# A change to a kernel

A Trainium2 kernel in Tile. Each change is traced through the code before it is run; then its result is given, and at the end why.

## The inputs

From the reference program:

~~~python
D_MODEL = 1024
BATCH = 1
SEQ = 2048
DEPTH = 1
EPS = 1e-6
NEG_INF = -1e30
A_HEADS = 8
A_HEAD_DIM = 64
A_WIDTH = A_HEADS * A_HEAD_DIM
DILATED_PATTERNS = ((128, 1), (512, 4), (2048, 16))
A_BLOCK = 64
REL_BUCKETS = 32
REL_MAX_DISTANCE = 1024
B_HEADS = 8
B_Q_LORA = 256
B_KV_LORA = 128
B_QK_NOPE = 64
B_QK_ROPE = 32
B_V_DIM = 64
B_WIDTH = B_HEADS * B_V_DIM
ROPE_THETA = 10000.0
B_Q_BLOCK = 128
MIX_WIDTH = A_WIDTH + B_WIDTH
IN_PROJ_WIDTH = 3 * A_WIDTH + B_Q_LORA + B_KV_LORA + B_QK_ROPE
N_GROUPS = 4
EXPERTS_PER_GROUP = 8
N_EXPERTS = N_GROUPS * EXPERTS_PER_GROUP
TOP_K_IN_GROUP = 2
EXPERT_FF = 256
MOE_BLOCK = 128
kernel_name = "hymba_dilated_mla_hmoe_encoder"
_drawn_inputs = setup_inputs
def setup_inputs(seed: int = 0) -> dict:
    key = jax.random.key(seed)
    ks = jax.random.split(key, 24)
    f32 = jnp.float32
    nrm = lambda k, shape, fan_in: jax.random.normal(k, shape, f32) * (fan_in ** -0.5)
    gain = lambda k, shape: 1.0 + 0.02 * jax.random.normal(k, shape, f32)
    return {
        "x": jax.random.normal(ks[0], (BATCH, SEQ, D_MODEL), f32),
        "g_attn_norm": gain(ks[1], (DEPTH, D_MODEL)),
        "w_in": nrm(ks[2], (DEPTH, D_MODEL, IN_PROJ_WIDTH), D_MODEL),
        "rel_bias": 0.5 * jax.random.normal(ks[3], (REL_BUCKETS, A_HEADS), f32),
        "g_q_latent": gain(ks[4], (DEPTH, B_Q_LORA)),
        "w_q_up": nrm(ks[5], (DEPTH, B_Q_LORA, B_HEADS * (B_QK_NOPE + B_QK_ROPE)), B_Q_LORA),
        "g_kv_latent": gain(ks[6], (DEPTH, B_KV_LORA)),
        "w_kv_up": nrm(ks[7], (DEPTH, B_KV_LORA, B_HEADS * (B_QK_NOPE + B_V_DIM)), B_KV_LORA),
        "g_out_a": gain(ks[8], (DEPTH, A_WIDTH)),
        "g_out_b": gain(ks[9], (DEPTH, B_WIDTH)),
        "w_out": nrm(ks[10], (DEPTH, MIX_WIDTH, D_MODEL), MIX_WIDTH),
        "g_ffn_norm": gain(ks[11], (DEPTH, D_MODEL)),
        "w_router_group": nrm(ks[12], (DEPTH, D_MODEL, N_GROUPS), D_MODEL),
        "b_router_group": 0.01 * jax.random.normal(ks[13], (DEPTH, N_GROUPS), f32),
        "w_router_expert": nrm(ks[14], (DEPTH, D_MODEL, N_EXPERTS), D_MODEL),
        "b_router_expert": 0.01 * jax.random.normal(ks[15], (DEPTH, N_EXPERTS), f32),
        "w_gate": nrm(ks[16], (DEPTH, N_EXPERTS, D_MODEL, EXPERT_FF), D_MODEL),
        "w_up": nrm(ks[17], (DEPTH, N_EXPERTS, D_MODEL, EXPERT_FF), D_MODEL),
        "w_down": nrm(ks[18], (DEPTH, N_EXPERTS, EXPERT_FF, D_MODEL), EXPERT_FF),
        "g_final": gain(ks[19], (D_MODEL,)),
    }
def setup_inputs(seed=0):
    import zlib
    import numpy as np
    out = dict(_drawn_inputs(seed))
    spreads = {}
    factors = {'g_q_latent': 3.161,
     'g_out_a': 3.303,
     'g_out_b': 3.027,
     'g_ffn_norm': 2.773,
     'b_router_group': 5.816,
     'b_router_expert': 6.113,
     'g_final': 2.838}
    for name, (base, spread) in spreads.items():
        noise = np.random.default_rng([zlib.crc32(name.encode()), seed]).standard_normal(out[name].shape)
        drawn = base * np.exp(spread * noise) if base else spread * noise
        out[name] = __import__('jax').numpy.asarray(drawn.astype(out[name].dtype))
    for name, factor in factors.items():
        out[name] = (out[name] * factor).astype(out[name].dtype)
    return out
~~~

## The kernel

This version passes the check below. Parts that the changes do not touch are left out, as marked.

~~~python
import math
from contextlib import ExitStack
from itertools import chain
import numpy as np
import concourse.bass as bass
import concourse.tile as tile
from concourse import mybir
from concourse.ap import dram_disjoint_views
from concourse.masks import make_identity
F32 = mybir.dt.float32
F32R = mybir.dt.float32r
F16 = mybir.dt.float16
BF16 = mybir.dt.bfloat16
I32 = mybir.dt.int32
# ... lines 15 to 17 left out
PSUM = bass.MemoryType.PSUM
S, D = 2048, 1024
# ... lines 20 to 22 left out
E, FF = 32, 256
# ... lines 24 to 28 left out
class K:
    def __init__(self, tc, io, dram):
        self.tc, self.nc, self.io, self.dram = tc, tc.nc, io, dram
    def rsqrt(self, pool, out, ss, n, inv_n, name):
# ... lines 33 to 36 left out
        yi = y.bitcast(I32)
        nc.vector.tensor_single_scalar(t[:, 3].bitcast(I32), v.bitcast(I32), 1, op=ALU.logical_shift_right)
        nc.vector.tensor_scalar(yi, t[:, 3].bitcast(I32), -1.0, 1597463007.0, op0=ALU.mult, op1=ALU.add)
# ... lines 40 to 49 left out
    def consts(self, ctx):
        nc, tc, io = self.nc, self.tc, self.io
        self.cp = ctx.enter_context(tc.tile_pool(name="consts", bufs=1))
        self.ident = self.cp.tile([128, 128], F32, name="ident")
        make_identity(nc, self.ident)
        self.css = self.cp.tile([128, 2, NT], F32, name="css")
        self.vbs = self.cp.tile([128, 2], F32, name="vb_scale")
        self.RF = self.cp.tile([128, 68], F32, name="rf")
        self.idx = self.cp.tile([128, E], I32, name="eidx")
# ... lines 59 to 64 stand in the diff
        nc, tc, io, dr = self.nc, self.tc, self.io, self.dram
        x = io["x"][0].rearrange("(i c) d -> c i d", c=NT)
        w_in = io["w_in"][0].rearrange("(j p) n -> p j n", p=128)
        with ExitStack() as ctx:
            hp = ctx.enter_context(tc.tile_pool(name="hT", bufs=1))
            c3 = ExitStack()
            rawp = c3.enter_context(tc.tile_pool(name="p1raw", bufs=2, side="right"))
            sm = ctx.enter_context(tc.tile_pool(name="p1sm", bufs=2))
            ev = ctx.enter_context(tc.tile_pool(name="p1ev", bufs=2))
            hT = [hp.tile([128, 8, S], F32R, name="hT_hi"), hp.tile([128, 8, S], F32R, name="hT_lo")]
            sq = hp.tile([128, 1], F32, name="qkscale")
            nc.vector.memset(sq[0:64], 0.125)
            nc.vector.memset(sq[64:128], 1.0)
            vsc = hp.tile([128, 1], F32, name="va_scale")
            def split(hi, lo, src):
                nc.scalar.activation(hi, src, AF.Copy)
                nc.vector.tensor_sub(lo, src, hi)
# ... lines 82 to 88 left out
            PASS = ((0, 0), (0, 1), (1, 0))
            wp = ctx.enter_context(tc.tile_pool(name="p1w", bufs=1))
            pt = ctx.enter_context(tc.tile_pool(name="p1pt", bufs=2, space=PSUM))
            pm = ctx.enter_context(tc.tile_pool(name="p1pm", bufs=4, space=PSUM))
            c1, c4 = ExitStack(), ExitStack()
            cev = c4.enter_context(tc.tile_pool(name="p1cev", bufs=2, side="right"))
# ... lines 95 to 104 left out
            rope = cev.tile([128, 2, NT, 16], F32, name="rope", bufs=1)
            wraw = []
            for h in range(2):
# ... lines 108 to 110 left out
                wraw.append(rv)
            load_x(1)
            nc.scalar.dma_start(rope, io["rope"])
            def norm_x(c):
                xn = xns[c] = xp.tile([128, D], F32, name="xn", bufs=3)
                ss = sm.tile([128, 2], F32, name="ss")
                nc.scalar.activation(xn, xts[c], AF.Square, accum_out=ss[:, 0:1])
# ... lines 118 to 125 left out
            def stage_b(c):
                xn = xns.pop(c)
                for q in range(2):
                    ps = pt.tile([128, 4, 128], F32, name="pT")
                    for j in range(4):
                        nc.tensor.transpose(ps[:, j], xn[:, (4 * q + j) * 128:(4 * q + j + 1) * 128], self.ident)
                    sl = (slice(None), slice(4 * q, 4 * q + 4), slice(c * 128, c * 128 + 128))
                    nc.scalar.activation(hT[0][sl], ps, AF.Copy)
                    nc.vector.tensor_sub(hT[1][sl], ps, hT[0][sl])
            def stage_c(c):
# ... lines 136 to 142 left out
                cj = cev.tile([128, 256], BF16, name="c_junk")
                nc.scalar.activation(cj, ps[:, 0:256], AF.Square, accum_out=self.css[:, 0, c:c + 1])
                nc.scalar.activation(cj[:, 0:128], ps[:, 256:384], AF.Square, accum_out=self.css[:, 1, c:c + 1])
                cs = cev.tile([128, 416], F32, name="c_sb")
                nc.scalar.activation(cs, ps[:, :416], AF.Copy)
                t = cev.tile([128, 4, 16], F32, name="c_rope")
                x1, x2, co, si = cs[:, 384:400], cs[:, 400:416], rope[:, 0, c], rope[:, 1, c]
                for i, (u, v) in enumerate(((x1, co), (x2, si), (x1, si), (x2, co))):
                    nc.gpsimd.tensor_mul(t[:, i], u, v)
                nc.gpsimd.tensor_sub(x1, t[:, 0], t[:, 1])
                nc.gpsimd.tensor_add(x2, t[:, 2], t[:, 3])
# ... lines 154 to 159 stand in the diff
            split_c(1)
            stage_a(1)
            rs = norm_x(2)
            stage_c(0)
# ... lines 164 to 173 left out
            def split_job(i):
# ... lines 175 to 185 left out
                else:
                    for q in range(2):
                        src = r.rearrange("p (j q h n) -> p j q h n", j=8, q=2, h=2)[:, :, q]
                        dst = [t.rearrange("p (j h q n) -> p j h q n", j=8, h=2, q=2)[:, :, :, q] for t in w]
                        split(dst[0], dst[1], src)
                ws[i] = [t.rearrange("p (j n) -> p j n", j=8) for t in w]
            def vscale():
                am = sm.tile([128, 4], F32, name="vmax")
                for i in range(2):
# ... lines 195 to 200 stand in the diff
            tb = c1.enter_context(tc.tile_pool(name="p1tb", bufs=2, space=PSUM))
            tables = self.bias_tables(rawp, hT[0][:, :, 1280:2048], tb)
            vb = self.vb_scale(rawp, pt, sm)
            for c in range(NT):
# ... lines 205 to 228 left out
            vts = [ev.tile([128, 4, VW], F16, name=f"v_sb{i}", bufs=1) for i in range(2)]
            for t in vts:
                nc.vector.memset(t, 1.0)
            for i, (kind, g) in enumerate(jobs):
# ... lines 233 to 242 left out
                if kind == "v":
                    for c in range(NT):
                        ps = pm.tile([128, 512], F32, name="pm")
                        n = 0
                        for a, b in PASS:
# ... lines 248 to 253 left out
                        nc.scalar.activation(vt[:, :, 0:64], pv, AF.Copy, scale=vsc)
                        nc.vector.scalar_tensor_tensor(vt[:, :, 65:129], pv, vsc, vt[:, :, 0:64],
                                                       op0=ALU.mult, op1=ALU.subtract)
# ... lines 257 to 259 left out
                else:
                    for hh in range(2):
                        for n4 in range(4):
                            ps = pm.tile([128, 512], F32, name="pm")
                            n = 0
                            for a, b in PASS:
# ... lines 266 to 273 left out
                            nc.scalar.activation(qs[0], ps, AF.Copy, scale=sq)
                            nc.vector.scalar_tensor_tensor(qs[1], ps, sq, qs[0], op0=ALU.mult, op1=ALU.subtract)
                            for t in range(2):
                                nc.sync.dma_start(dr["qk"][2 * g + hh, t, :, n4 * 512:n4 * 512 + 512], qs[t].bitcast(F32))
    def pow2_scale(self, sm, psp, am, k, scale, inv_dram=None, inv=None):
        nc = self.nc
        m = sm.tile([128, 8], F32, name="p2")
        ps = psp.tile([128, 4, 128], F32, name="pT")
        nc.tensor.matmul(ps[:, 0, 0:2], self.ones, am[:, 0:2], start=True, stop=True)
# ... lines 283 to 285 left out
        nc.vector.tensor_mul(m[:, 6:7], am[:, 2:3], am[:, 2:3])
        nc.vector.scalar_tensor_tensor(m[:, 0:1], m[:, 0:1], k, m[:, 6:7], op0=ALU.mult, op1=ALU.mult)
        nc.vector.tensor_scalar(m[:, 1:2], m[:, 0:1], 1e-30, 1e30, op0=ALU.max, op1=ALU.min)
        mi = m.bitcast(I32)
        nc.vector.tensor_scalar(mi[:, 1:2], mi[:, 1:2], 1, None, op0=ALU.logical_shift_right)
        nc.vector.tensor_scalar(mi[:, 1:2], mi[:, 1:2], float(127 << 22), None, op0=ALU.add)
        nc.vector.tensor_single_scalar(mi[:, 2:3], mi[:, 1:2], 0x7F800000, op=ALU.bitwise_and)
        nc.vector.tensor_scalar(scale.bitcast(I32), mi[:, 2:3], -1.0, float((127 + 14 + 127) << 23),
                                op0=ALU.mult, op1=ALU.add)
        dst = mi[:, 3:4] if inv is None else inv.bitcast(I32)
# ... lines 296 to 299 left out
    def v_copies(self):
# ... lines 301 to 307 left out
        for e, i0 in enumerate((0, 6, 116, 122)):
# ... lines 309 to 317 left out
        for e, i0 in enumerate((0, 24, 80, 104)):
# ... lines 319 to 321 left out
    def vb_scale(self, pool, psp, sm):
# ... lines 323 to 327 left out
        am = self.cp.tile([128, 4], F32, name="vbmax")
        nc.vector.memset(am[:, 1:2], 0.0)
        yield
        nc.scalar.activation(j.rearrange("p (h n) -> p h n", h=8), w.rearrange("p (h n) -> p h n", h=8)[:, :, 64:128],
                             AF.Square, accum_out=am[:, 0:1])
        nc.vector.tensor_reduce(am[:, 2:3], g, axis=AX.X, op=ALU.max, apply_absolute_value=True)
        yield
        yield from self.pow2_scale(sm, psp, am, 128.0, self.vbs[:, 0:1], None, self.vbs[:, 1:2])
    def bias_tables(self, pool, hi, psp):
# ... lines 337 to 343 left out
        nc.vector.memset(rb, -1e30)
# ... lines 345 to 353 left out
        def table(src, n, dst):
            ps = psp.tile([128, 512], F32, name="pT")
            nc.tensor.matmul(ps[:8, :n], rbh, src, start=True, stop=False)
            nc.tensor.matmul(ps[:8, :n], rbl, src, start=False, stop=True)
# ... lines 358 to 368 left out
        for aa in range(4):
            src = v4[:, (3 - aa) * 96:(7 - aa) * 96]
            nc.sync.dma_start(AP(dr["r4"], aa * 3072, [[384, 8], [1, 384]]), src)
# ... lines 372 to 375 left out
    def pre3(self):
        nc, tc, dr = self.nc, self.tc, self.dram
        self.c_pre = ExitStack()
        self.pre = self.c_pre.enter_context(tc.tile_pool(name="p3pre", bufs=1, side="right"))
# ... lines 380 to 386 left out
    def pre4(self, step):
        nc, io = self.nc, self.io
        f = lambda t: t[:, 0:1536].rearrange("p (k n) -> p k n", k=2)
        if step == 0:
            self.wq = [f(self.pre.tile([128, S], F32R, name=n)) for n in ("QA16", "KA")]
            self.wqraw = f(self.pre.tile([128, S], F32R, name="KB").bitcast(F32))
            nc.sync.dma_start(self.wqraw, io["w_q_up"][0].rearrange("(k p) n -> p k n", p=128))
            nc.sync.dma_start(self.glat[:, 0:2], io["g_q_latent"][0].rearrange("(k p) -> p k", p=128))
            nc.sync.dma_start(self.glat[:, 2:3], io["g_kv_latent"].rearrange("a p -> p a"))
# ... lines 396 to 401 stand in the diff
    def pre_b(self, step):
        nc, io, dr = self.nc, self.io, self.dram
        if step == 0:
            self.raw2 = self.pre.tile([128, 8, 128], F32, name="t16")
            nc.sync.dma_start(self.raw2.rearrange("p h n -> p (h n)"), io["w_kv_up"][0])
        else:
# ... lines 408 to 410 left out
            t = self.pre.tile([128, S], F32R, name="KB").bitcast(F32)
# ... lines 412 to 414 left out
    def load_qk(self, h, pool):
        nc, dr = self.nc, self.dram
        QA = self.Qs[h, 16] = pool.tile([128, S], F32R, name="QA16")
        for t in range(2):
            nc.sync.dma_start(QA[64 * t:64 * t + 64].bitcast(F32), dr["qk"][h, t, 0:64])
        self.Ks[h] = [pool.tile([128, S], F32R, name=n) for n in ("KA", "KB")]
# ... lines 421 to 423 left out
    def phase3(self):
        nc, tc, io, dr = self.nc, self.tc, self.io, self.dram
        with ExitStack() as ctx:
            q1 = ctx.enter_context(tc.tile_pool(name="p3q", bufs=1))
            wk = ctx.enter_context(tc.tile_pool(name="p3w", bufs=3))
# ... lines 429 to 435 left out
            def perm_q(h, pat, r):
                if r == 0:
                    Qs[h, pat] = q1.tile([128, S], F32R, name=f"QA{pat}", bufs=1)
                Q, src = Qs[h, pat], Qs[h, 16]
                if pat == 1:
                    nc.scalar.activation(Q.rearrange("p (t c y) -> p t c y", c=16, y=8)[:, 4 * r:4 * r + 4],
                                         src.rearrange("p (c t y) -> p t c y", c=16, y=8)[:, 4 * r:4 * r + 4], AF.Copy)
                else:
                    nc.scalar.activation(
                        Q.rearrange("p (r t a y) -> p r t a y", r=4, t=4, a=4)[:, r],
                        src.rearrange("p (a r t y) -> p r t a y", a=4, r=4, t=4)[:, r], AF.Copy)
            def load_v(p):
                R = 8 * VW
                t = vp.tile([128, 63, 2, VW], F16, name="v")
                f = t.rearrange("p b h n -> p b (h n)")
                def ld(np_, b0, nb, src):
                    nc.sync.dma_start(f[:np_, b0:b0 + nb], AP(src, p * 2 * VW, [[R, np_], [np_ * R, nb], [1, 2 * VW]]))
# ... lines 453 to 483 left out
            SLOT = {(pat, w): n for pat in (16, 4, 1) for n, w in enumerate(w for p, ws in units if p == pat for w in ws)}
# ... lines 485 to 521 left out
            def qk(s):
                h, pat, ws = seq[s]
                Q = Qs[h, pat]
                KA, KB = Ks[h]
                ps = psS.tile([128, 512], F32, name="S")
# ... lines 527 to 535 left out
            def soft1(s):
# ... lines 537 to 542 left out
                for w in ws:
# ... lines 544 to 555 left out
                    nc.vector.tensor_tensor_reduce(
                        out, in0, tb, scale=-1.0, scalar=1e38, op0=ALU.add, op1=ALU.min,
                        accum_out=res[:, SLOT[pat, w], 65:66])
                    o += n
                d["sb"] = sb
            def soft2(s):
# ... lines 562 to 574 left out
                for i in range(nw):
                    dst = pp[:, i * n:i * n + n].rearrange("p (h a x) -> p h a x", h=2, a=na)
                    src = sb[:, i * n:i * n + n].rearrange("p (a h x) -> p h a x", h=2, a=na)
                    nc.gpsimd.tensor_sub(dst, src, res[:, s0 + i, 65:66, None, None].to_broadcast([128, 2, na, nx // 2]))
            def soft3(s):
                pp, n = state[s]["P"], state[s]["n"]
                nc.scalar.activation(pp[:, 0:n], pp[:, 0:n], AF.Exp, scale=-1.0)
            def trans(s):
# ... lines 583 to 585 left out
                hi = wk.tile([128, 4, 128], F16, name="phi", bufs=4)
                lo = wk.tile([128, 4, 128], F16, name="plo", bufs=4)
# ... lines 588 to 602 left out
                for b0, b1, nk in runs:
                    nc.scalar.activation(hi[:nk, b0:b1], ps[:nk, b0:b1], AF.Copy)
                d["T"] = (hi, lo, blocks, runs, ps)
            def low(s):
                hi, lo, _, runs, ps = state[s]["T"]
                for b0, b1, nk in runs:
                    nc.vector.tensor_sub(lo[:nk, b0:b1], ps[:nk, b0:b1], hi[:nk, b0:b1])
            def pv(s):
                h, pat, ws = seq[s]
                d = state.pop(s)
                hi, lo, blocks = d["T"][:3]
# ... lines 614 to 621 left out
                for wi, w in enumerate(ws):
                    bl = [x for x in blocks if x[0] == w]
                    o = ps[:, w0 + wi]
                    for n, (_, b, vb, nk) in enumerate(bl):
# ... lines 626 to 629 left out
                        nc.tensor.matmul(o, lo[:nk, b], V[:, 0:65], start=False, stop=last)
                if u == g1 - 1:
                    idx = SLOT[pat, units[g0][1][0]]
                    nc.scalar.activation(results(h, pat)[:, idx:idx + nw, 0:65], ps[:, :nw], AF.Copy)
# ... lines 634 to 636 left out
            for s in range(NS + 5):
# ... lines 638 to 661 left out
                if 0 <= s - 4 < NS:
                    low(s - 4)
                if 0 <= s - 5 < NS:
                    pv(s - 5)
# ... lines 666 to 691 stand in the diff
            psM = ctx.enter_context(tc.tile_pool(name="p4M", bufs=2, space=PSUM))
            psO = ctx.enter_context(tc.tile_pool(name="p4O", bufs=1, space=PSUM))
            psX = ctx.enter_context(tc.tile_pool(name="p4X", bufs=1, space=PSUM))
            mz = [pp.tile([128, 4, 97], F32, name=f"mz{i}") for i in range(2)]
# ... lines 696 to 698 left out
            def load_q(h):
                qraw[h] = self.slot(7 + h % 2, F32)[:, 0:NT * 96].rearrange("p (a b) -> p a b", a=NT)
                nc.sync.dma_start(qraw[h], dr["q"][h])
            def prep(h, i):
                d = QK[h % 2]
                n4 = i // 2
                sl = slice(512 * n4, 512 * n4 + 512)
                ps = psX.tile([128, 512], F32, name="X")
# ... lines 707 to 720 stand in the diff
                qt, kc = divmod(i, 4)
                if i == 0:
# ... lines 723 to 729 stand in the diff
                    nc.vector.tensor_reduce(mz[m % 2][:, qt, 96:97], part[m][:, qt], axis=AX.X, op=ALU.max)
            def mrow(m):
                h, n = divmod(m, 4)
# ... lines 733 to 740 stand in the diff
                h, n = divmod(m, 4)
                d = QK[h % 2]
                sl = slice(n * 512, n * 512 + 512)
                if j == 0:
                    state[s] = (psS.tile([128, 2, 512], F32, name="S"),)
# ... lines 746 to 760 stand in the diff
                nc.vector.tensor_sub(lo[:, :, 0:LV], p32[:, :, 0:LV], hi[:, :, 0:LV])
                nc.gpsimd.tensor_sub(lo[:, :, LV:512], p32[:, :, LV:512], hi[:, :, LV:512])
            def pv(s):
                m, kp = divmod(s, 8)
                h, n = divmod(m, 4)
                hi, lo, _ = state.pop(s)
# ... lines 767 to 769 left out
                for j in range(2):
                    kt = 2 * kp + j
                    V = VB[:, kt, h]
                    for qt in range(4):
                        q = slice(128 * qt, 128 * qt + 128)
                        c0 = 129 * qt
                        own = 129 if qt < 3 else 65
                        nc.tensor.matmul(o[:, c0:c0 + own], hi[:, j, q], V[:, 0:own], start=(kt == 0 and qt == 0),
# ... lines 778 to 781 left out
                        nc.tensor.matmul(o[:, c0:c0 + 65], lo[:, j, q], V[:, 0:65], start=False,
                                         stop=(kt == 15 and qt == 3), skip_group_check=True)
                if kp == 7:
                    os = wk.tile([128, 4, 129], F32, name="os", bufs=1)
                    nc.scalar.activation(os.rearrange("p a n -> p (a n)")[:, 0:452], o[:, 0:452], AF.Copy)
# ... lines 787 to 800 left out
            for s in range(NS + 2):
# ... lines 802 to 821 left out
                        preps = list(range(8))
                    self.ahead5(s - (HB - 1) * 32)
                elif s == NS:
                    lows(s - 1)
# ... lines 826 to 832 stand in the diff
        pq = ctx.enter_context(tc.tile_pool(name="p2q", bufs=2, space=PSUM))
        pv = ctx.enter_context(tc.tile_pool(name="p2v", bufs=1, space=PSUM))
        px = ctx.enter_context(tc.tile_pool(name="p2x", bufs=1, space=PSUM))
        wq = self.wq
        calls = {}
        def load_c(c):
            calls[c] = wk.tile([128, 384], F32, name="c", bufs=4)
            nc.sync.dma_start(calls[c], dr["c"][c, :, 0:384])
        raw2, cs, gkv = self.raw2, self.cs, self.glat[:, 2:3]
        kr = self.slot(8, F32)[:, 0:NT * 96].rearrange("p (a b) -> p a b", a=NT)
# ... lines 843 to 848 stand in the diff
        nc.gpsimd.memset(VB[:, :, :, 64:65], 1.0)
        cts, cns, qss = {}, {}, {}
        def stage_a1(c):
            cn = cns[c] = wk.tile([128, 384], F32, name="cn", bufs=2)
            cl = calls.pop(c)
            nc.scalar.activation(cn[:, 0:256], cl[:, 0:256], AF.Copy, scale=rs[:, 0, c:c + 1])
            nc.scalar.activation(cn[:, 256:384], cl[:, 256:384], AF.Copy, scale=rs[:, 1, c:c + 1])
            if c + 4 < NT:
                load_c(c + 4)
        def stage_a2(c):
            cn = cns.pop(c)
            ps = pt.tile([128, 4, 128], F32, name="pT")
# ... lines 861 to 863 left out
            sl = slice(128 * c, 128 * c + 128)
            nc.scalar.activation(cq[0], ps[:, 0:2], AF.Copy)
            nc.scalar.activation(ckvT[0][:, sl], ps[:, 2], AF.Copy)
            nc.vector.tensor_sub(cq[1], ps[:, 0:2], cq[0])
            nc.vector.tensor_sub(ckvT[1][:, sl], ps[:, 2], ckvT[0][:, sl])
            cts[c] = cq
        def stage_b(c):
            cq = cts.pop(c)
            ps = pq.tile([128, 2, 512], F32, name="pq")
            for half in range(2):
                n = 0
                for a, b in PASS:
                    for k in range(2):
                        nc.tensor.matmul(ps[:, half, 0:384], cq[a][:, k], wq[b][:, k, 384 * half:384 * half + 384],
# ... lines 878 to 880 left out
            for n, (a, b) in enumerate(PASS):
                nc.tensor.matmul(v, ckvT[a][:, 128 * c:128 * c + 128], wkv[b][:, :, 64:128], start=(n == 0), stop=(n == 2))
            q4 = ps[:, :, 0:384].rearrange("p b (h n) -> p b h n", h=4)
            qs = qss[c] = wk.tile([128, 2, 4, 96], F32, name="qs", bufs=2)
            nc.scalar.activation(qs[:, :, :, 0:64], q4[:, :, :, 0:64], AF.Copy)
            rt = wk.tile([128, 4, 8, 16], F32, name="rt")
            cb, sb = (cs[:, i, c][:, None, None, :].to_broadcast([128, 2, 4, 16]) for i in range(2))
            for i, (x, y) in enumerate(((64, cb), (80, sb), (64, sb), (80, cb))):
# ... lines 889 to 894 left out
            nc.scalar.activation(VB[:, c, :, 0:64], v, AF.Copy, scale=vsc)
            nc.vector.scalar_tensor_tensor(VB[:, c, :, 65:129], v, vsc, VB[:, c, :, 0:64], op0=ALU.mult, op1=ALU.subtract)
        def krows(n4):
            ps = pt.tile([128, 4, 128], F32, name="pT")
            for j in range(4):
# ... lines 900 to 931 stand in the diff
                stage_a1(c + 2)
            if c + 1 < NT:
                stage_a2(c + 1)
            stage_b(c)
# ... lines 936 to 943 stand in the diff
                kprep(c // 4)
        qprep(NT - 1)
    def open5(self):
        nc, tc, io, dr = self.nc, self.tc, self.io, self.dram
        self.c5, self.c5n = ExitStack(), ExitStack()
        p = self.c5.enter_context(tc.tile_pool(name="p5wo", bufs=1))
        def slot(i, dt=F32R):
            t = p.tile([128, 2048], F32R, name=f"s{i}")
            return t if dt == F32R else t.bitcast(dt)
        self.slot = slot
# ... lines 954 to 960 left out
    def ahead5(self, t):
        nc, tc, io, dr = self.nc, self.tc, self.io, self.dram
        wsrc = io["w_out"][0].rearrange("(a p j) n -> a p j n", a=2, p=128)
        hi, lo = self.wo
# ... lines 965 to 978 left out
        if t == -7:
            self.wraw5 = []
            for q in range(4):
                self.wraw5.append(self.slot(4 + q, F32).rearrange("p (a b) -> p a b", a=2))
                nc.sync.dma_start(self.wraw5[q], wsrc[q // 2, :, 2 * (q % 2):2 * (q % 2) + 2])
        if t == -4:
            nc.gpsimd.tensor_mul(self.wr, self.wr, self.gfp.to_broadcast([128, 8, 36]))
            nc.scalar.activation(self.wrs[:, :, 0:36], self.wr, AF.Copy)
# ... lines 987 to 994 left out
        if t >= -30:
            m1, m2, m3, sq = self.merge1, self.merge2, self.merge3, self.squares
            steps = {-28: [(self.load, 0), (self.load, 1), (self.load, 2)], -14: [(m1, 0)], -10: [(m1, 1)], -6: [(m1, 2)],
                     12: [(self.load_ob, 0), (self.load_ob, 1)], 17: [(m3, 0), (m3, 1)], 18: [(sq, 0), (sq, 1)],
                     19: [(self.rms, 0)], 20: [(self.load, 3), (self.load, 4)], 23: [(self.scale, 0)], 25: [(m1, 3)]}
            for f, c in steps.get(t, ()):
                f(c)
            for c, t0 in enumerate((-13, -9, -5, 26)):
                if 0 <= t - t0 < 5:
                    m2(c, [t - t0])
        if 2 <= t < 18:
            j, half = divmod(t - 2, 2)
            if t % 4 == 2:
                hi.append(self.slot(j // 2).rearrange("p (a b) -> p a b", a=2))
            g = self.gab[:, j // 4, j % 4:j % 4 + 1]
            n = slice(512 * half, 512 * half + 512)
            nc.scalar.activation(hi[j // 2][:, j % 2, n], self.wraw5[j // 2][:, j % 2, n], AF.Copy, scale=g)
        if 22 <= t < 30:
            j = t - 22
            if j % 2 == 0:
                lo.append(self.slot((8, 4, 5, 6)[j // 2]).rearrange("p (a b) -> p a b", a=2))
            g = self.gab[:, j // 4, j % 4:j % 4 + 1]
            nc.vector.scalar_tensor_tensor(lo[j // 2][:, j % 2], self.wraw5[j // 2][:, j % 2], g, hi[j // 2][:, j % 2],
                                           op0=ALU.mult, op1=ALU.subtract)
    def funcs5(self):
# ... lines 1020 to 1025 left out
        self.tab0 = p.tile([128, 16, 2], I32, name="tab0")
        wk = self.c5n.enter_context(tc.tile_pool(name="p5n", bufs=1, side="right"))
        sm = self.c5n.enter_context(tc.tile_pool(name="p5ns", bufs=3, side="right"))
# ... lines 1029 to 1100 left out
        def scale(c):
# ... lines 1102 to 1113 left out
        self.merge1, self.merge2, self.merge3, self.scale = merge1, merge2, merge3, scale
    def phase5(self):
        nc, tc, io, dr = self.nc, self.tc, self.io, self.dram
        PASS = ((0, 0), (0, 1), (1, 0))
# ... lines 1118 to 1126 left out
        sm = self.sm5 = self.c6.enter_context(tc.tile_pool(name="p5s", bufs=2))
        pr = self.c6.enter_context(tc.tile_pool(name="p5r", bufs=1, space=PSUM, side="right"))
        pgA = self.pgA = self.c6.enter_context(tc.tile_pool(name="p6g", bufs=1, space=PSUM, side="right"))
        with ExitStack() as ctx:
            ctx.push(self.c5n)
            wk = ctx.enter_context(tc.tile_pool(name="p5w", bufs=2))
# ... lines 1133 to 1136 left out
            pt = cps.enter_context(tc.tile_pool(name="p5t", bufs=2, space=PSUM))
# ... lines 1138 to 1140 left out
            merge1, merge2, merge3, scale = self.merge1, self.merge2, self.merge3, self.scale
# ... lines 1142 to 1151 left out
                    ps = pt.tile([128, 4, 128], F32, name="pT")
# ... lines 1153 to 1177 left out
                    nc.vector.tensor_add(x1, d["pt"].rearrange("p a b -> p (a b)"), x1)
                else:
                    n = slice(512 * half, 512 * half + 512)
                    nc.vector.tensor_add(x1[:, n], d["ps"][half], x1[:, n])
                if half != 0:
                    nc.sync.dma_start(dr["x1"][128 * c:128 * c + 128], x1)
            def square(c, half=None):
# ... lines 1185 to 1189 left out
                if half is None:
                    nc.scalar.activation(d["h2"].rearrange("p a b -> p (a b)"), d["x1"], AF.Square,
                                         accum_out=d["ssx"][:, 0:1])
                else:
                    nc.scalar.activation(d["ps"][half], d["x1"][:, 512 * half:512 * half + 512], AF.Square,
                                         accum_out=d["ssx"][:, half:half + 1])
# ... lines 1196 to 1207 left out
            def trans2(c, qs=(0, 1)):
# ... lines 1209 to 1212 left out
                for q in qs:
                    ps = pt.tile([128, 4, 128], F32, name="pT")
# ... lines 1215 to 1219 left out
                    hi, lo = st["hT"]
# ... lines 1221 to 1237 left out
            def logits(c):
                hi, lo = st.pop("hT")
# ... lines 1240 to 1256 left out
            def route(g):
                t0, N = GROUPS[g]
                L = LG.pop(g)[:, 0:N]
                V, T = nc.vector, sm.tile([128, 12, 4], F32, name="rt1", bufs=2)
                W = sm.tile([128, 6, 1 if N == 1 else 4, 32], F32, name=f"rt2_{N == 1:d}", bufs=1)[:, :, 0:N]
# ... lines 1262 to 1388 left out
            def choose():
# ... lines 1390 to 1392 left out
                W = sm.tile([128, 2, 32], F32, name="cho", bufs=1)
                I = sm.tile([128, 2, 2], I32, name="choi", bufs=1)
                key, sk = W[:, 0], W[:, 1, 0:8]
# ... lines 1396 to 1408 left out
            def bump():
# ... lines 1410 to 1412 left out
                W = sm.tile([128, 2, 32], F32, name="cho", bufs=1)[:, 0]
# ... lines 1414 to 1417 left out
            def finish():
# ... lines 1419 to 1422 left out
                W = sm.tile([128, 6, 1, 32], F32, name="rt2_1", bufs=1)[:, :, 0]
                I = sm.tile([128, 4, 32], I32, name="fini", bufs=1)
                key, sk = W[:, 0], W[:, 1]
# ... lines 1426 to 1548 left out
            def half_split(e, i, w, eng):
                m, half = divmod(i, 2)
                src = stages.pop((e, i))
                if m < 2:
                    hi, lo = (w[0][2 * b + half][:, :, m] for b in range(2))
                    src = src.rearrange("p (j n) -> p j n", j=4)
                else:
                    hi, lo = (t[:, half] for t in w[1])
# ... lines 1557 to 1568 left out
                    ps = pt.tile([128, 4, 128], F32, name="pT")
# ... lines 1570 to 1691 left out
            slot = self.slot
# ... lines 1693 to 1710 left out
            self.pp = [self.c0.enter_context(tc.tile_pool(name="p6" + name, bufs=bufs, space=PSUM))
# ... lines 1712 to 1755 left out
        ps = self.pp[3].tile([128, 2, 128], F32, name="ph")
# ... lines 1757 to 1765 left out
        ps = self.pp[1].tile([128, 2, 512], F32, name="pd")
        for half in range(2):
# ... lines 1768 to 1775 left out
    def moe(self):
        nc, tc, io, dr = self.nc, self.tc, self.io, self.dram
        PASS = ((0, 0), (0, 1), (1, 0))
        wsrc, tab, gather, slot = self.wsrc, self.tab, self.gather, self.slot
        c0, c1 = self.c0, ExitStack()
        with c0:
            rp = c1.enter_context(tc.tile_pool(name="p6r", bufs=2, side="right"))
            wk = c0.enter_context(tc.tile_pool(name="p6w", bufs=2))
            sm = c0.enter_context(tc.tile_pool(name="p6m", bufs=4))
            one = c0.enter_context(tc.tile_pool(name="p6o", bufs=1))
            pgB, _, pt, _ = self.pp
# ... lines 1787 to 1796 left out
            def split_piece(raw, dst, i, eng=nc.vector):
                m, half = divmod(i, 2)
                src = raw[m][:, 1024 * half:1024 * half + 1024]
                if m < 2:
                    hi, lo = (dst[0][2 * b + half][:, :, m] for b in range(2))
                    src = src.rearrange("p (j n) -> p j n", j=4)
                else:
                    hi, lo = (t[:, half] for t in dst[1])
# ... lines 1805 to 1818 left out
                    ps = pt.tile([128, 4, 128], F32, name="pT")
# ... lines 1820 to 1845 left out
            twos, ones = list(range(2, R2)), list(range(E - 1, max(R2, 2) - 1, -1))
# ... lines 1847 to 1950 left out
    def final(self):
        nc, tc, io, dr = self.nc, self.tc, self.io, self.dram
        out = io["out"][0].rearrange("(i c) d -> c i d", c=NT)
        with ExitStack() as ctx:
            wk = ctx.enter_context(tc.tile_pool(name="p7w", bufs=NT))
# ... lines 1956 to 1958 left out
            sm = ctx.enter_context(tc.tile_pool(name="p7s", bufs=4))
# ... lines 1960 to 1991 left out
    half, me = 16, 8
# ... lines 1993 to 2061 left out
~~~

## The check

Each version is built for the chip and then run in the instruction-level simulator with its race detector on. The run must end, and the outputs must be finite and agree with the reference within bounds. A version can fail by a data race, a semaphore race, a deadlock, NaN or inf, wrong values, a read of memory that it has not written, or a refusal by the build. The simulator fills memory that was never written with NaN and refuses most reads of bytes that still belong to an earlier tile. Tile gives a tile its slot at its first write; tiles of one tag take their slots in the order in which the code first writes them, while other ready work may be reordered; a deadlock over slots is found when the kernel is built. The race detector takes semaphore waits and drains, with what follows from them, as order. Queue order serves between TensorE's matmuls and transposes, except in the row-tile case below; on another engine it does not order a compute instruction's write after an earlier compute instruction's read, whatever the distance. It also counts as data races, when nothing orders them, two engines on one PSUM bank and 32-partition quadrant, reads included; two matmuls from different row tiles of one tiling mode into one bank and quadrant; and two Pool instructions in which different Q7 cores both read or both write the same 16 partitions, the cores being counted from each operand's start partition. A wait on an engine's compute instruction covers its earlier compute instructions. Most reads of SBUF or PSUM bytes last written under another tensor's name are refused, padding included.

## Change 1, to the kernel above

~~~diff
--- before.py
+++ after.py
@@ -59,6 +59,10 @@
         self.novf = self.cp.tile([128, 1], I32, name="novf")
         self.idx2 = self.cp.tile([128, 6], I32, name="eidx2")
         self.glat = self.cp.tile([128, 3], F32, name="glat")
+        self.mam = self.cp.tile([128, 6], F32, name="mla_norms")
+        self.mls = self.cp.tile([128, 3], F32, name="mla_scale")
+        self.ln64 = self.cp.tile([128, 1], F32, name="ln64")
+        nc.gpsimd.memset(self.ln64, math.log(64.0))
         self.ones = self.cp.tile([128, 128], F32, name="ones")
         nc.gpsimd.memset(self.ones, 1.0)
     def phase1(self):
@@ -154,6 +158,9 @@
                 nc.sync.dma_start(dr["c"][c], cs)
             def split_c(h):
                 split(wcv[0][:, 4 * h:4 * h + 4], wcv[1][:, 4 * h:4 * h + 4], wraw[h])
+                cj = cev.tile([128, 256], BF16, name="c_junk")
+                nc.scalar.activation(cj[:, 0:128].rearrange("p (j n) -> p j n", j=4), wraw[h][:, :, 384:416], AF.Square,
+                                     accum_out=self.mam[:, 3 + h:4 + h])
             stage_a(0)
             split_c(0)
             stage_b(0)
@@ -195,6 +202,7 @@
                     nc.scalar.activation(hT[0][:, :, 1792:], raws[i].rearrange("p (j n) -> p j n", j=8), AF.Square, accum_out=am[:, i:i + 1])
                     yield
                 nc.vector.tensor_reduce(am[:, 2:3], gb, axis=AX.X, op=ALU.max, apply_absolute_value=True)
+                nc.vector.tensor_copy(self.mam[:, 5:6], am[:, 2:3])
                 yield
                 yield from self.pow2_scale(sm, pt, am, float(D), vsc, dr["va_inv"])
             vs = vscale()
@@ -396,6 +404,7 @@
         else:
             k = step - 1
             g = self.glat[:, k:k + 1]
+            nc.scalar.activation(self.wq[1][:, k], self.wqraw[:, k], AF.Square, scale=g, accum_out=self.mam[:, k:k + 1])
             nc.scalar.activation(self.wq[0][:, k], self.wqraw[:, k], AF.Copy, scale=g)
             nc.vector.scalar_tensor_tensor(self.wq[1][:, k], self.wqraw[:, k], g, self.wq[0][:, k],
                                            op0=ALU.mult, op1=ALU.subtract)
@@ -666,26 +675,53 @@
                     h, u = divmod(s - 5, U)
                     if h % 2 and u in (3, 11, 19):
                         put(h // 2, {3: 16, 11: 1, 19: 4}[u])
+    def qk_scales(self, sm, psp):
+        nc = self.nc
+        V = nc.vector
+        t = sm.tile([128, 16], F32, name="qks", bufs=1)
+        ps = psp.tile([128, 4, 128], F32, name="pT")
+        nc.tensor.matmul(ps[:, 0, 0:6], self.ones, self.mam, start=True, stop=True)
+        V.tensor_copy(t[:, 0:6], ps[:, 0, 0:6])
+        g = self.mam[:, 5:6]
+        V.tensor_add(t[:, 6:7], t[:, 0:1], t[:, 1:2])
+        V.tensor_scalar(t[:, 6:7], t[:, 6:7], 256.0, None, op0=ALU.mult)
+        V.tensor_add(t[:, 7:8], t[:, 3:4], t[:, 4:5])
+        V.tensor_scalar(t[:, 7:8], t[:, 7:8], g, g, op0=ALU.mult, op1=ALU.mult)
+        V.tensor_scalar(t[:, 7:8], t[:, 7:8], 8.0, None, op0=ALU.mult)
+        V.tensor_add(t[:, 7:8], t[:, 7:8], t[:, 2:3])
+        V.tensor_scalar(t[:, 7:8], t[:, 7:8], 128.0, None, op0=ALU.mult)
+        V.tensor_scalar(t[:, 8:10], t[:, 6:8], 1e-30, 1e30, op0=ALU.max, op1=ALU.min)
+        ti = t.bitcast(I32)
+        V.tensor_scalar(ti[:, 8:10], ti[:, 8:10], 1, None, op0=ALU.logical_shift_right)
+        V.tensor_scalar(ti[:, 8:10], ti[:, 8:10], float(127 << 22), None, op0=ALU.add)
+        V.tensor_single_scalar(ti[:, 10:12], ti[:, 8:10], 0x7F800000, op=ALU.bitwise_and)
+        V.tensor_scalar(self.mls.bitcast(I32)[:, 0:2], ti[:, 10:12], -1.0, float((127 + 14 + 127) << 23),
+                        op0=ALU.mult, op1=ALU.add)
+        V.tensor_scalar(ti[:, 12:14], ti[:, 10:12], -float(14 << 23), None, op0=ALU.add)
+        V.tensor_scalar(self.mls[:, 2:3], t[:, 12:13], t[:, 13:14], 96 ** -0.5, op0=ALU.mult, op1=ALU.mult)
     def mla(self):
         nc, tc, io, dr = self.nc, self.tc, self.io, self.dram
-        SC = 96 ** -0.5
-        LN64 = math.log(64.0)
         LV = 256
         PASS = ((0, 0), (0, 1), (1, 0))
         with ExitStack() as ctx:
             self.open5()
             pq = ctx.enter_context(tc.tile_pool(name="p4q", bufs=1))
             pp = ctx.enter_context(tc.tile_pool(name="p4", bufs=1))
-            names = ("Qh", "Ql", "Kh", "Kl")
-            QK = [{n: self.slot(i) for i, n in enumerate(names)}, {n: pq.tile([128, S], F32R, name=n) for n in names}]
+            names = ("K1", "K2", "Q1", "Q2", "Q3")
+            half = [self.slot(i, F16) for i in range(3)]
+            QK = [{n: half[i // 2][:, S * (i % 2):S * (i % 2) + S] for i, n in enumerate(names)},
+                  {n: pq.tile([128, S], F16, name=n) for n in names}]
+            K3 = pq.tile([128, S], F16, name="K3")
+            sq, sk, es = (self.mls[:, i:i + 1] for i in range(3))
             ckvT = [self.slot(4), self.slot(5)]
             wkv = self.slot(6).rearrange("p (a h n) -> p a h n", a=2, h=8)
             wkv = [wkv[:, 0], wkv[:, 1]]
             VB = pp.tile([128, NT, 8, VW], F16, name="VB")
             vsc, vinv = self.vbs[:, 0:1], self.vbs[:, 1:2]
-            sm = ctx.enter_context(tc.tile_pool(name="p4sm", bufs=2))
+            sm = self.sm4 = ctx.enter_context(tc.tile_pool(name="p4sm", bufs=2))
+            self.qlp = ctx.enter_context(tc.tile_pool(name="p4ql", bufs=2))
             with ExitStack() as c2:
-                self.mla_prep(c2, SC, PASS, VB, ckvT, wkv, QK, vsc)
+                self.mla_prep(c2, PASS, VB, ckvT, wkv, QK, K3, vsc)
             self.c_pre.close()
             wk = ctx.enter_context(tc.tile_pool(name="p4w", bufs=3))
             psS = ctx.enter_context(tc.tile_pool(name="p4S", bufs=2, space=PSUM))
@@ -707,14 +743,11 @@
                 if i % 2 == 0:
                     for n, (a, b) in enumerate(PASS):
                         nc.tensor.matmul(ps, wkv[b][:, h], ckvT[a][:, sl], start=(n == 0), stop=(n == 2))
-                    nc.scalar.activation(d["Kh"][0:64, sl], ps[0:64], AF.Copy)
-                    nc.vector.tensor_sub(d["Kl"][0:64, sl], ps[0:64], d["Kh"][0:64, sl])
+                    self.put_k(d, ps, sl)
                 else:
                     for j in range(4):
                         nc.tensor.transpose(ps[0:96, 128 * j:128 * j + 128], qraw[h][:, 4 * n4 + j], self.ident)
-                    nc.scalar.activation(d["Qh"][0:96, sl], ps[0:96], AF.Copy, scale=SC)
-                    nc.vector.scalar_tensor_tensor(d["Ql"][0:96, sl], ps[0:96], SC, d["Qh"][0:96, sl],
-                                                   op0=ALU.mult, op1=ALU.subtract)
+                    self.put_q(d, ps, sl)
             def maxpass(m, i):
                 h, n = divmod(m, 4)
                 d = QK[h % 2]
@@ -723,7 +756,7 @@
                     part[m] = sm.tile([128, 4, 4], F32, name="part")
                 ps = psM.tile([128, 512], F32, name="M")
                 q0 = n * 512 + qt * 128
-                nc.tensor.matmul(ps, d["Qh"][0:96, q0:q0 + 128], d["Kh"][0:96, kc * 512:kc * 512 + 512],
+                nc.tensor.matmul(ps, d["Q1"][0:96, q0:q0 + 128], d["K1"][0:96, kc * 512:kc * 512 + 512],
                                  start=True, stop=True)
                 nc.vector.tensor_reduce(part[m][:, qt, kc:kc + 1], ps, axis=AX.X, op=ALU.max)
                 if kc == 3:
@@ -733,8 +766,9 @@
                 ps = psX.tile([128, 512], F32, name="X")
                 for qt in range(4):
                     nc.tensor.transpose(ps[0:97, 128 * qt:128 * qt + 128], mz[m % 2][:, qt], self.ident)
-                nc.vector.tensor_scalar(QK[h % 2]["Qh"][96:97, n * 512:n * 512 + 512], ps[96:97], -1.0, LN64,
-                                        op0=ALU.mult, op1=ALU.add)
+                q3 = QK[h % 2]["Q3"][:, n * 512:n * 512 + 512]
+                nc.vector.tensor_scalar(q3[32:33], ps[96:97], -2.0 ** -15, None, op0=ALU.mult)
+                nc.scalar.activation(q3[96:97], ps[96:97], AF.Copy, scale=-2.0 ** -15)
             state = {}
             def scores(s, j):
                 m, kp = divmod(s, 8)
@@ -746,15 +780,18 @@
                 ps = state[s][0]
                 k0 = (2 * kp + j) * 128
                 kt = slice(k0, k0 + 128)
-                nc.tensor.matmul(ps[:, j], d["Kh"][0:97, kt], d["Qh"][0:97, sl], start=True, stop=False)
-                nc.tensor.matmul(ps[:, j], d["Kh"][0:96, kt], d["Ql"][0:96, sl], start=False, stop=False)
-                nc.tensor.matmul(ps[:, j], d["Kl"][0:96, kt], d["Qh"][0:96, sl], start=False, stop=True)
+                nc.tensor.matmul(ps[:, j], d["K1"][:, kt], d["Q1"][:, sl], start=True, stop=False)
+                nc.tensor.matmul(ps[:, j], d["K2"][:, kt], d["Q2"][:, sl], start=False, stop=False)
                 if j == 1:
+                    for i in range(2):
+                        r = slice(64 * i, 64 * i + 33)
+                        nc.tensor.matmul(ps[:, i], K3[r, k0 - 128 + 128 * i:k0 + 128 * i], d["Q3"][r, sl],
+                                         start=False, stop=True)
                     hi = wk.tile([128, 2, 512], F16, name="hi", bufs=4)
                     p32 = wk.tile([128, 2, 512], F32, name="p32")
                     lo = wk.tile([128, 2, 512], F16, name="lo", bufs=4)
-                    nc.scalar.activation(hi, ps, AF.Exp)
-                    nc.scalar.activation(p32, ps, AF.Exp)
+                    nc.scalar.activation(hi, ps, AF.Exp, scale=es, bias=self.ln64)
+                    nc.scalar.activation(p32, ps, AF.Exp, scale=es, bias=self.ln64)
                     state[s] = (hi, lo, p32)
             def lows(s):
                 hi, lo, p32 = state[s]
@@ -826,7 +863,22 @@
                 if s >= 3 and s % 2 == 1:
                     pv(s - 3)
                     pv(s - 2)
-    def mla_prep(self, ctx, SC, PASS, VB, ckvT, wkv, QK, vsc):
+    def put_k(self, d, ps, sl):
+        nc, sk = self.nc, self.mls[0:64, 1:2]
+        nc.scalar.activation(d["K1"][0:64, sl], ps[0:64], AF.Copy, scale=sk)
+        nc.vector.scalar_tensor_tensor(d["K2"][0:64, sl], ps[0:64], sk, d["K1"][0:64, sl], op0=ALU.mult, op1=ALU.subtract)
+        nc.sync.dma_start(d["K2"][64:128, sl], d["K1"][0:64, sl])
+    def put_q(self, d, ps, sl):
+        nc, sq = self.nc, self.mls[0:96, 0:1]
+        nc.scalar.activation(d["Q1"][0:96, sl], ps[0:96], AF.Copy, scale=sq)
+        ql = self.qlp.tile([128, 512], F16, name="ql")
+        nc.vector.scalar_tensor_tensor(ql[0:96], ps[0:96], sq, d["Q1"][0:96, sl], op0=ALU.mult, op1=ALU.subtract)
+        nc.sync.dma_start(d["Q2"][0:64, sl], d["Q1"][0:64, sl])
+        nc.sync.dma_start(d["Q1"][96:128, sl], d["Q1"][64:96, sl])
+        nc.sync.dma_start(d["Q2"][64:128, sl], ql[0:64])
+        nc.sync.dma_start(d["Q3"][0:32, sl], ql[64:96])
+        nc.sync.dma_start(d["Q3"][64:96, sl], ql[64:96])
+    def mla_prep(self, ctx, PASS, VB, ckvT, wkv, QK, K3, vsc):
         nc, tc, io, dr = self.nc, self.tc, self.io, self.dram
         wk = ctx.enter_context(tc.tile_pool(name="p2w", bufs=2))
         pt = ctx.enter_context(tc.tile_pool(name="p2t", bufs=2, space=PSUM))
@@ -843,6 +895,7 @@
         calls.update(enumerate(self.c4))
         nc.gpsimd.memset(kr[:, :, 0:64], 0.0)
         nc.sync.dma_start(kr[:, :, 64:96], AP(dr["c"], 384, [[416, 128], [128 * 416, NT], [1, 32]]))
+        nc.scalar.activation(wkv[1][:, :, 0:64], raw2[:, :, 0:64], AF.Square, scale=gkv, accum_out=self.mam[:, 2:3])
         nc.scalar.activation(wkv[0], raw2, AF.Copy, scale=gkv)
         nc.vector.scalar_tensor_tensor(wkv[1], raw2, gkv, wkv[0], op0=ALU.mult, op1=ALU.subtract)
         rs = self.css
@@ -900,32 +953,31 @@
                 nc.tensor.transpose(ps[0:96, j], kr[:, 4 * n4 + j], self.ident)
             sl = slice(512 * n4, 512 * n4 + 512)
             src = ps[64:96].rearrange("p a b -> p (a b)")
-            d = QK[0]
-            nc.scalar.activation(d["Kh"][64:96, sl], src, AF.Copy)
-            nc.vector.tensor_sub(d["Kl"][64:96, sl], src, d["Kh"][64:96, sl])
-            for n in ("Kh", "Kl"):
-                nc.gpsimd.tensor_copy(QK[1][n][64:96, sl], d[n][64:96, sl])
+            sk = self.mls[64:96, 1:2]
+            hi, lo = QK[0]["K1"][64:96, sl], QK[1]["Q2"][64:96, sl]
+            nc.scalar.activation(hi, src, AF.Copy, scale=sk)
+            nc.vector.scalar_tensor_tensor(lo, src, sk, hi, op0=ALU.mult, op1=ALU.subtract)
+            for d in QK:
+                nc.sync.dma_start(d["K1"][96:128, sl], lo)
+            for t, r in ((K3, 0), (K3, 64), (QK[1]["K1"], 64)):
+                nc.sync.dma_start(t[r:r + 32, sl], hi)
         def kprep(n4):
             sl = slice(512 * n4, 512 * n4 + 512)
             ps = pt.tile([128, 4, 128], F32, name="pT")
             pf = ps.rearrange("p a b -> p (a b)")
             for n, (a, b) in enumerate(PASS):
                 nc.tensor.matmul(pf, wkv[b][:, 0], ckvT[a][:, sl], start=(n == 0), stop=(n == 2))
-            nc.scalar.activation(QK[0]["Kh"][0:64, sl], pf[0:64], AF.Copy)
-            nc.vector.tensor_sub(QK[0]["Kl"][0:64, sl], pf[0:64], QK[0]["Kh"][0:64, sl])
+            self.put_k(QK[0], pf, sl)
         def qprep(c):
             if c % 4 == 0:
                 qss["ps"] = px.tile([128, 4, 128], F32, name="xq")
             ps = qss["ps"]
             nc.tensor.transpose(ps[0:96, c % 4], qss.pop(c)[:, 0, 0], self.ident)
             if c % 4 == 3:
-                sl = slice(128 * (c - 3), 128 * (c + 1))
-                pf = ps.rearrange("p a b -> p (a b)")
-                nc.scalar.activation(QK[0]["Qh"][0:96, sl], pf[0:96], AF.Copy, scale=SC)
-                nc.vector.scalar_tensor_tensor(QK[0]["Ql"][0:96, sl], pf[0:96], SC, QK[0]["Qh"][0:96, sl],
-                                               op0=ALU.mult, op1=ALU.subtract)
+                self.put_q(QK[0], ps.rearrange("p a b -> p (a b)"), slice(128 * (c - 3), 128 * (c + 1)))
         for c in range(2):
             stage_a1(c)
+        self.qk_scales(self.sm4, pt)
         stage_a2(0)
         for c in range(NT):
             if c + 2 < NT:
@@ -936,8 +988,8 @@
             if c >= 1:
                 qprep(c - 1)
             if c == 2:
-                for d in QK:
-                    nc.gpsimd.memset(d["Kh"][96:97].bitcast(F32), 1.0)
+                for r in (32, 96):
+                    nc.gpsimd.memset(K3[r:r + 1], 2.0 ** 15)
             if c in (4, 6, 8, 10):
                 krows(c // 2 - 2)
             if c % 4 == 3:
~~~

### Trace

1. The hunks in order.
 - `consts`: adds `mam` [128,6], `mls` [128,3] and `ln64` [128,1].
 - `split_c`: a Square into tag `c_junk`, accumulating to `mam` 3+h.
 - `vscale`: copies `am[:, 2:3]` to `mam` 5.
 - `pre4`: a Square into `wq[1][:, k]`, accumulating to `mam` k.
 - `qk_scales`: new; one tile of tag `pT`, tile `qks`, writes `mls`.
 - `mla`: F32R operands become F16 K1, K2, Q1, Q2, Q3, plus one shared K3; new pool `p4ql`.
 - `prep`, `maxpass`, `mrow`, `scores`: new operand names, the shift row, the third product, Exp with pointer scale and bias.
 - `put_k`, `put_q`, `krows`, `kprep`, `qprep`: scaled splits and partition-moving DMAs.
 - `mla_prep`: a Square into `wkv[1]`, accumulating to `mam` 2; K3 rows 32 and 96 are memset.

2. Who writes all of `mam` before the ones matmul reads `self.mam`? Columns 3 and 4 come from `split_c(0)` and `split_c(1)`. Column 5 comes from `vscale`, 0 and 1 from `pre4` steps 1 and 2, and 2 from the Square before `wkv[0]` is made. `self.qk_scales(self.sm4, pt)` follows all of these. Shapes: `cj[:, 0:128]` becomes [128,4,32], against `wraw[h][:, :, 384:416]`, also [128,4,32]. The junk in `wq[1]` and `wkv[1][:, :, 0:64]` is overwritten by the subtraction that follows. Column 5 is used per partition without a sum, as `pow2_scale` uses `am[:, 2:3]`; the load of `gb` is left out.

3. Do the scales keep fp16 finite? The query norm squared is at most 256·Σ(gw)². For keys, 128·(Σnope + 8·g²·Σrope) gives 1024·g² on the rope part and 128 on the nope part. These match contraction lengths 256, 1024 and 128. Halving the bit pattern and adding 127<<22 gives a value not below the root; the mask keeps its power of two p, and the root is below 2p. Exponent field 268−(127+e) = 141−e means scale 2^14/p, so values stay below 2^15, under 65504. `ti[:, 12:14]` is p·2^-14, the inverse. `mls[:, 2:3]` is both inverses times 96^-0.5, which is right for `es`. The integer additions run through fp32; an error of under 128 units before the mask can move a power of two only at its edge, and headroom of two remains.

4. Is small-value precision lost? With the drawn factors, Σ(gw)² for Q is about 768·10, times 256 is 2e6, root 1400, p = 1024, scale 16. An element near 3.2 becomes 50, with low part near 0.01. Keys: 128·(512+about 300) is 1e5, root about 320, p = 256, scale 64. Low parts lie mostly above the fp16 normal limit 6e-5, and what falls below is negligible beside 50.

5. Does the product contain every term?
 - K1·Q1: rows 0:96 are high·high; rows 96:128 are K rope low against `Q1[64:96]` copied, rope high.
 - K2·Q2: rows 0:64 K nope low · Q high; rows 64:128 K nope high · `ql[0:64]`.
 - K3·Q3: K rope high · `ql[64:96]`, and the shift row.

 Only low·low is missing, as in the old three passes.

6. Are all 128 rows written for both heads' sets? QK[0] K1: 0:64 by `put_k`, 64:96 by `hi`, 96:128 by DMA of `lo`. QK[1] K1: 64:96 and 96:128 by DMA, 0:64 by `put_k` in `prep`. K2, Q1 and Q2 are complete by the DMAs. K3 rows 0:32 and 64:96 come from `krows` for n4 0..3, rows 32 and 96 from the memsets. Q3 has 0:32 and 64:96 from `ql`, 32 and 96 from `mrow`. `maxpass` reads only 0:96. `lo` borrows `QK[1]["Q2"][64:96]`; head 1's `put_q` rewrites it later in program order, and Tile orders the DMA reads before that write.

7. The slot views: F32R [128,2048] as F16 gives 4096 columns. i = 0..4 lands at halves 0,0,1,1,2, offsets 0,2048,0,2048,0. Slots 0 to 2 are reclaimed at t = 2, i.e. s = 226, after head 6 ends at s = 223, and head 7 is in QK[1]. Pool `p4q` held 32 KiB; it now holds 20+4 KiB, with 2 KiB more for `ql`. The constants grow by well under 1 KiB.

8. The shift. `mrow` writes −m·2^-15 to rows 32 and 96, and K3 holds 2^15 there. The bound on m is 2^30, so the row is at most 2^15. Expected m is near 1.5e5, giving about 5. Rounding by 2^-11 shifts every key of a query equally and cancels in the division; a power-of-two factor makes the rounding on VectorE and ScalarE the same question. `ln64` now enters as the Exp bias, unrounded. VectorE and ScalarE both read `ps[96:97]`: could they collide on one bank? Tile serialises any two engines on a bank within a tensor. The one-input move from partition 96 to 32 has legal starts.

9. The row-tiled matmuls, first pair kp = 0: at j = 1, k0 = 128. i = 0 takes K3 columns 0:128, rows 0:33; i = 1 takes 128:256, rows 64:97. At kp = 7, k0 = 1920: columns 1792:1920 and 1920:2048. Do two row tiles meet in a bank? `ps` [128,2,512] F32 is two banks; tile row 0 always goes to bank j=0, row 64 to j=1, in either of the two buffers. Preceding writes of each bank are full-array matmuls, another tiling mode. The PSUM page of the Trainium skill states the collision for row tiles of one mode in one bank and quadrant, which this avoids. 33 rows from 64 fit a 64-row tile, and both operands start on the same partition. Each bank has one start, then accumulates, and stop comes on its last write; both Exps come after.

10. Operand legality: `put_k`, `put_q` and `krows` read one PSUM tensor and one SBUF tensor at the same start partition, with pointer scalars there too. The DMAs are fp16 to fp16, SBUF to SBUF, with partitions in dim 0, so no cast falls on the sync queue. The K3 memsets write disjoint partitions 32 and 96. Activation scale and bias pointers are [P,1] F32, P being the input's partitions.

11. Slot deadlock? `qk_scales` takes one `pT` and reads it out before `stage_a2(0)`. `ql` has two buffers, each freed by three DMAs that depend on nothing later. In `pre4` the Square now touches tag `KA` before `QA16` is written; the tags are distinct, and their former holders are accessed earlier in code. `c_junk` rotates over two buffers with no later reader.

12. Weighing: no fault was found. The riskiest access is the pair of 33-row matmuls accumulating into banks begun by full-array ones; `ps[:, i]` with `r = slice(64 * i, 64 * i + 33)` closes it, one row tile per bank. Residual doubt lies in the left-out `gb` load and in numerics near routing ties. The forecast is that the version passes.

Verdict before the run: it passes the check (chance of passing: 80 in 100).

### Result

The version passed the check.

## Why change 1 passed

A near version deadlocked:

~~~text
DeadlockException: Deadlock detected!
Tile s0_9263 (needed by I-9530, InstTensorScalarPtr from kernel.py::868) is waiting for a slot of tag 's0' (without tag= or offset=, a tile's tag is its name) of pool 'p5wo' (bufs=1); all of that tag's slots are held by s0_9262.
Tile pT_9585 (needed by I-9586, InstMatmult from kernel.py::952) is waiting for a slot of tag 'pT' (without tag= or offset=, a tile's tag is its name) of pool 'p2t' (bufs=2); all of that tag's slots are held by pT_9525, pT_9537.
If the tiles on a line above must be live at the same time, raise bufs= for their tag or give some of them another tag.
  line 2109, in kernel: with tile.TileContext(nc) as tc:
~~~

From that version to this one:

~~~diff
--- before.py
+++ after.py
@@ -709,5 +709,6 @@
             pp = ctx.enter_context(tc.tile_pool(name="p4", bufs=1))
             names = ("K1", "K2", "Q1", "Q2", "Q3")
-            QK = [{n: self.slot(i // 2, F16)[:, S * (i % 2):S * (i % 2) + S] for i, n in enumerate(names)},
+            half = [self.slot(i, F16) for i in range(3)]
+            QK = [{n: half[i // 2][:, S * (i % 2):S * (i % 2) + S] for i, n in enumerate(names)},
                   {n: pq.tile([128, S], F16, name=n) for n in names}]
             K3 = pq.tile([128, S], F16, name="K3")
~~~

The easiest place to break was storage of the first operand set. `slot(i)` creates a new tile named `s{i}` at every call, and pool `p5wo` has `bufs=1`. With this helper, two F16 operands live together fit in one F32R slot only as views of one tile. `half = [self.slot(i, F16) for i in range(3)]` makes that tile once; `half[i // 2]` then cuts it at column 0 or 2048.

The near version called `self.slot(i // 2, F16)` per name, so K1 and K2 became two tiles of tag `s0`. The message has `s0_9263` waiting at an InstTensorScalarPtr while `s0_9262` holds the slot. The waiting write is likely K2's `scalar_tensor_tensor` in `put_k`; K1, written just before it, holds the slot. K1 cannot be released: `krows` still fills its rows, and `scores` reads K1 and K2 together. The `pT` wait follows: the second half of the cycle is likely `krows`' transpose, with `put_k`'s source among the held `pT` tiles. The deciding rule, one live tile per slot of a tag, comes from the message and the code.

The other risks close too. All terms but low·low are present, every row read is written, and the two 33-row products go to different banks.

On a chip. No chip run of this version is shown, and a pass in the simulator leaves that open.

The trace in hindsight. The forecast was right. Steps 5, 6 and 9 carry it: complete terms, written rows, one row tile per bank. Step 7 worked out the halves but never asked whether K1 and K2 share one tile object, and step 11's deadlock check left tag `s0` out; that was the real edge.

Step 7 is false in "Slots 0 to 2 are reclaimed at t = 2, i.e. s = 226". `ahead5` takes `self.slot(j // 2)` when `t % 4 == 2`: slot 0 at t = 2, slot 1 at t = 6, slot 2 at t = 10, so s = 226, 230 and 234 with eight heads. All still follow s = 223.

The result settles for this check the doubts over the left-out `gb` load and routing ties. Step 2 rested on that left-out load.

To carry over. When several operands are packed as views into one slot of a `bufs=1` pool, check that the allocating helper is called once per slot and not once per view, since each call makes a separate tile that waits for the same slot.
